# A change to a kernel

A Trainium2 kernel in raw Bass. Each change is traced through the code before it is run; then its result is given, and at the end why.

## The inputs

From the reference program:

~~~python
D_MODEL = 1024
BATCH = 1
SEQ = 128
DEPTH = 2
DEC_BATCH = 1
DEC_SEQ = 256
PAST_LEN = 128
GRID_W = 64
N_HEADS = 8
N_KV_HEADS = 2
HEAD_DIM = 64
GQA_GROUP = N_HEADS // N_KV_HEADS
AXIS_ROPE_DIM = HEAD_DIM // 2
ROPE_THETA = 10000.0
Q_BLOCK = 128
ATT_Q = N_HEADS * HEAD_DIM
ATT_KV = N_KV_HEADS * HEAD_DIM
CONV_CH = 512
CONV_K = 31
FOURIER_GROUPS = 4
FOURIER_GROUP_CH = 128
FOURIER_CH = FOURIER_GROUPS * FOURIER_GROUP_CH
SGU_GROUPS = 4
SGU_GROUP_CH = 128
SGU_CH = SGU_GROUPS * SGU_GROUP_CH
CHUNK = 128
FFN_DIM = 2816
N_SUBLAYERS = 3
N_MOD = 3 * N_SUBLAYERS
EVEN_IN = ATT_Q + 2 * ATT_KV + 2 * CONV_CH
EVEN_OUT = ATT_Q + CONV_CH
ODD_IN = FOURIER_CH + 2 * SGU_CH
ODD_OUT = FOURIER_CH + SGU_CH
N_EVEN = (DEPTH + 1) // 2
N_ODD = DEPTH // 2
RMS_EPS = 1e-6
LN_EPS = 1e-5
kernel_name = 'hybrid_diffusion_prefix_trunk_step'
_drawn_inputs = setup_inputs
def setup_inputs(seed: int = 0) -> dict:
    key = jax.random.key(seed)
    ks = jax.random.split(key, 25)
    def nrm(k, shape, s):
        return jax.random.normal(k, shape, jnp.float32) * s
    return {
        'x_prompt': nrm(ks[0], (BATCH, SEQ, D_MODEL), 1.0),
        'x_sample': nrm(ks[1], (DEC_BATCH, DEC_SEQ, D_MODEL), 1.0),
        'cache_k': nrm(ks[2], (DEC_BATCH, N_EVEN, PAST_LEN, N_KV_HEADS, HEAD_DIM), 1.0),
        'cache_v': nrm(ks[3], (DEC_BATCH, N_EVEN, PAST_LEN, N_KV_HEADS, HEAD_DIM), 1.0),
        'c': nrm(ks[4], (DEC_BATCH, D_MODEL), 1.0),
        'c_ctx': nrm(ks[5], (D_MODEL,), 1.0),
        'w_mod': nrm(ks[6], (DEPTH, D_MODEL, N_MOD * D_MODEL), 0.3 * D_MODEL ** -0.5),
        'b_mod': nrm(ks[7], (DEPTH, N_MOD * D_MODEL), 0.01),
        'norm_g': 1.0 + nrm(ks[8], (DEPTH, N_SUBLAYERS, D_MODEL), 0.05),
        'ffn_w_in': nrm(ks[9], (DEPTH, 2, D_MODEL, 2 * FFN_DIM), D_MODEL ** -0.5),
        'ffn_w_out': nrm(ks[10], (DEPTH, 2, FFN_DIM, D_MODEL), FFN_DIM ** -0.5),
        'ev_w_in': nrm(ks[11], (N_EVEN, D_MODEL, EVEN_IN), D_MODEL ** -0.5),
        'ev_w_out': nrm(ks[12], (N_EVEN, EVEN_OUT, D_MODEL), EVEN_OUT ** -0.5),
        'q_norm_g': 1.0 + nrm(ks[13], (N_EVEN, HEAD_DIM), 0.05),
        'k_norm_g': 1.0 + nrm(ks[14], (N_EVEN, HEAD_DIM), 0.05),
        'conv_w': nrm(ks[15], (N_EVEN, CONV_K, CONV_CH), CONV_K ** -0.5),
        'conv_b': nrm(ks[16], (N_EVEN, CONV_CH), 0.01),
        'conv_norm_g': 1.0 + nrm(ks[17], (N_EVEN, CONV_CH), 0.05),
        'conv_norm_b': nrm(ks[18], (N_EVEN, CONV_CH), 0.01),
        'od_w_in': nrm(ks[19], (N_ODD, D_MODEL, ODD_IN), D_MODEL ** -0.5),
        'od_w_out': nrm(ks[20], (N_ODD, ODD_OUT, D_MODEL), ODD_OUT ** -0.5),
        'sgu_norm_g': 1.0 + nrm(ks[21], (N_ODD, SGU_CH), 0.05),
        'sgu_norm_b': nrm(ks[22], (N_ODD, SGU_CH), 0.01),
        'sgu_w': nrm(ks[23], (N_ODD, SGU_GROUPS, CHUNK, CHUNK), CHUNK ** -0.5),
        'sgu_b': 1.0 + nrm(ks[24], (N_ODD, SGU_GROUPS, CHUNK), 0.01),
    }
def setup_inputs(seed=0):
    import zlib
    import numpy as np
    out = dict(_drawn_inputs(seed))
    spreads = {}
    factors = {'cache_k': 8.0,
     'cache_v': 8.0,
     'b_mod': 3.836,
     'q_norm_g': 8.0,
     'conv_b': 8.0,
     'conv_norm_g': 8.0,
     'conv_norm_b': 8.0,
     'sgu_norm_g': 8.0,
     'sgu_norm_b': 8.0,
     'sgu_b': 8.0}
    for name, (base, spread) in spreads.items():
        noise = np.random.default_rng([zlib.crc32(name.encode()), seed]).standard_normal(out[name].shape)
        drawn = base * np.exp(spread * noise) if base else spread * noise
        out[name] = __import__('jax').numpy.asarray(drawn.astype(out[name].dtype))
    for name, factor in factors.items():
        out[name] = (out[name] * factor).astype(out[name].dtype)
    return out
~~~

## The kernel

This version passes the check below. Parts that the changes do not touch are left out, as marked.

~~~python
from contextlib import ExitStack
import numpy as np
import concourse.bass as bass
import concourse.mybir as mybir
FP32 = mybir.dt.float32
F32R = mybir.dt.float32r
ALU = mybir.AluOpType
ACT = mybir.ActivationFunctionType
AX = mybir.AxisListType
P = 128
D_MODEL, CTX, LAT, PAST = 1024, 128, 256, 128
TOK = CTX + LAT
TT = TOK // P
SEGS = [(0, 0, CTX), (1, CTX, TOK)]
KT = D_MODEL // P
FFN = 2816
FT = FFN // P
# ... lines 18 to 21 left out
CT = CONV_CH // P
# ... lines 23 to 28 left out
N_SUB = 6
# ... lines 30 to 34 left out
RING = 4
MRING = 5
TRING = 6
STEP_TILES = [1, 2, 1, 2]
UNIT = 2048
HALF = UNIT // 2
FFN_OUT_UNITS = FT // 2
# ... lines 42 to 44 left out
UNIT0 = [sum(_sizes[:i]) for i in range(6)]
UNITS = sum(_sizes)
PAIR = 2 * P
PAIR_TILES = 2
# ... lines 49 to 61 stand in the diff
COND_ROWS = 32
A_BMOD, A_NORM_G, A_ROWS = 0, MODT, MODT + N_SUB * KT
B_BMOD, B_CONV_B = 0, MODT
B_CN_G, B_CN_B, B_SN_G, B_SN_B = (B_CONV_B + CT * i for i in range(1, 5))
# ... lines 66 to 68 left out
F_CH, F_LAT, F_CTX, F_N = 0, 2 * P, 2 * P + 4 * LAT, 2 * P + 4 * LAT + 2 * P
def shape_constants():
    ident = np.eye(P, dtype=np.float32)
# ... lines 72 to 87 left out
    return (ident, np.ascontiguousarray(rope, dtype=np.float32), np.ascontiguousarray(fourier, dtype=np.float32))
def weight_units(ffn_w_in, ffn_w_out, ev_w_in, ev_w_out, od_w_in, od_w_out):
# ... lines 90 to 98 left out
        layer, which = FFN_OF[s]
# ... lines 100 to 105 left out
    tiles = [(a0, a0 + CT), (4, 5), (0, 1), (2, 3), (a0 + 1, a0 + CT + 1), (a0 + 2, a0 + CT + 2), (a0 + 3, a0 + CT + 3)]
# ... lines 107 to 123 left out
def build(nc, cache_k, cache_v, c, c_ctx, sgu_w, sgu_b, k_ident, k_rope, k_fourier, w_units, w_pairs, w_rows,
          x_cols, cond_cols, cols_a, cols_b, conv_cols, y_cols, new_cache_k, new_cache_v):
    ctx = ExitStack()
    with ctx:
        def sb(name, shape, dt=FP32, stack=ctx):
            return stack.enter_context(nc.sbuf_tensor(name, shape, dt))
        def sem(name):
            return ctx.enter_context(nc.semaphore(name))
# ... lines 132 to 134 left out
        w_lo = sb("w_lo", [P, RING, UNIT], F32R)
        w_hi = sb("w_hi", [P, RING, UNIT], F32R)
        m_raw = sb("m_raw", [P, MRING, UNIT])
        x = sb("x", [P, KT, TOK])
        a_hi = sb("a_hi", [P, KT, TOK], F32R)
        a_lo = sb("a_lo", [P, KT, TOK], F32R)
        ident = sb("ident", [P, P])
        ones = sb("ones", [P, P])
        ones_mean = sb("ones_mean", [P, P])
        eps = sb("eps", [P, 1])
# ... lines 145 to 153 left out
        m_shift = sb("m_shift", [P, N_SUB, KT, 2])
        m_scale = sb("m_scale", [P, N_SUB, KT, 2])
        m_gate = sb("m_gate", [P, N_SUB, KT, 2])
        stat = sb("stat", [P, 32])
# ... lines 158 to 163 stand in the diff
        r.close()
        r = ExitStack()
        n_sq = sb("n_sq", [P, KT, TOK], stack=r)
# ... lines 167 to 172 stand in the diff
        tap_diag = sb("tap_diag", [P, DIAGS, P], stack=r)
        padded = sb("padded", [P, CT, PAD_N], stack=r)
        conv = sb("conv", [P, CT, CONV_N], stack=r)
        e_sig = sb("e_sig", [P, 2, TOK], stack=r)
        qk = sb("qk", [P, QT + 1, TOK], stack=r)
        qk_sq = sb("qk_sq", [P, QT + 1, TOK], stack=r)
# ... lines 179 to 198 left out
        o_v = sb("o_v", [P, CT, TOK], stack=r)
# ... lines 200 to 202 left out
        o_vn = sb("o_vn", [P, TT, CONV_CH], stack=r)
# ... lines 204 to 209 left out
        ps = ctx.enter_context(nc.psum_tensor("ps", [P, 8, 512], FP32))
        raw_in = [sem(f"raw_in{i}") for i in range(RING)]
        hi_done = sem("hi_done")
        lo_done = sem("lo_done")
        unit_done = sem("unit_done")
# ... lines 215 to 229 left out
        x_ready = sem("x_ready")
        y_done = sem("y_done")
        half_ready = sem("half_ready")
        sq_done, stat_done, root_done, rms_done, bc_done = (
            sem(n) for n in ("sq_done", "stat_done", "root_done", "rms_done", "bc_done"))
# ... lines 235 to 240 stand in the diff
        e_in, e_zero, sig_done, glu_done, conv_done = (
            sem(n) for n in ("e_in", "e_zero", "sig_done", "glu_done", "conv_done"))
# ... lines 243 to 256 left out
        conv_summed, v_summed = sem("conv_summed"), sem("v_summed")
        ln_added = sem("ln_added")
        o_in, o_copied, o_t, o_tc, o_z_done, o_z_copied, o_sgu, o_bias, o_four = (
# ... lines 260 to 277 left out
        def _(sp):
            def load_unit(u, i=0):
                sp.wait_ge(unit_done, u + 1 + RING * i)
                sp.dma_start(w_raw[:, slot(u), :].unsqueeze(1),
                             w_units[bass.ds(u + i * RING, 1)].rearrange("u p n -> p u n")).then_inc(raw_in[slot(u)], 16)
            def load_pair(k):
                sp.dma_start(first_pair(k), w_pairs[k]).then_inc(pair_in[k], 16)
            def load_tile(n, i=0):
                sp.wait_ge(tile_used, n + 1 + sum(STEP_TILES) * i)
                sp.dma_start(mod_rows(n % TRING).unsqueeze(1),
                             w_rows[bass.ds(n + sum(STEP_TILES) * i, 1)].rearrange("t p n -> p t n")
                             ).then_inc(tile_in[n % TRING], 16)
            def load_ffn(s):
                u0, n = UNIT0[s], TILE0[s]
                if s == 0:
# ... lines 293 to 302 left out
                    sp.wait_ge(mod_used, MRING)
                    for cnd, src in enumerate((c_ctx.unsqueeze(0), c)):
                        sp.dma_start(cond_row(cnd), src.to_broadcast([P, D_MODEL])).then_inc(rows_in, 16)
                else:
                    load_unit(u0)
                    load_unit(u0 + 1)
                    load_unit(u0 + 2)
                for _ in range(TILES_BEFORE[s]):
# ... lines 311 to 326 stand in the diff
                        load_tile(n)
                        n += 1
            sp.dma_start(cond_raw[:], cond_cols).then_inc(cond_in, 16)
            sp.dma_start(ident[:], k_ident).then_inc(const_in, 16)
            sp.dma_start(vec_a[:], cols_a).then_inc(vec_a_in, 16)
            for h in range(2):
                half = slice(h * KT // 2, (h + 1) * KT // 2)
                sp.dma_start(x[:, half, :], x_cols[:, half, :]).then_inc(x_in[h], 16)
# ... lines 335 to 340 left out
            for dst, src in ((rope[:], k_rope), (ck_nat[:], cache_k[0, 0].rearrange("t g d -> t (g d)")),
                             (v_nat[:, TT, :], cache_v[0, 0].rearrange("t g d -> t (g d)"))):
                sp.dma_start(dst, src).then_inc(e_in, 16)
            for n in range(5, M0_UNITS):
                load_unit(u + n)
            load_ffn(2)
            load_ffn(3)
            u = UNIT0[4]
            for j in range(M1_UNITS):
# ... lines 350 to 356 stand in the diff
                        sp.dma_start(bs[:, g, :], sgu_b[0, g:g + 1, :].to_broadcast([P, P])).then_inc(o_in, 16)
            load_ffn(5)
            for d in range(KT):
                sp.wait_ge(x_ready, KT * N_SUB + d + 1)
                sp.dma_start(y_cols[:, d, :], x[:, d, :]).then_inc(out_done, 16)
            sp.wait_ge(out_done, 16 * KT)
            sp.wait_ge(cache_out, 32)
        @block.gpsimd
        def _(pool):
            nc.gpsimd.memset(cond[:], 0.0).then_inc(setup, 1)
            nc.gpsimd.memset(ones[:], 1.0).then_inc(setup, 1)
# ... lines 368 to 377 stand in the diff
            pool.wait_ge(unit_done, RING + UNIT0[1])
            pool.wait_ge(a_ready, 2 * KT)
# ... lines 380 to 385 left out
            def add_channel_squares(m, sq):
                for j in range(1, CT):
# ... lines 388 to 390 left out
                    nc.gpsimd.tensor_tensor(sq[:, 0, :], sq[:, 0, :], sq[:, j, :], ALU.add).then_inc(ln_added, 1)
            add_channel_squares(0, qk_sq)
# ... lines 393 to 399 stand in the diff
                    pool.wait_ge(v_summed, j - 1)
                nc.gpsimd.tensor_tensor(o_vn[:, 0, 0:TOK], o_v[:, 0, :] if j == 1 else o_vn[:, 0, 0:TOK], o_v[:, j, :],
                                        ALU.add).then_inc(v_summed, 1)
# ... lines 403 to 407 left out
        def _(act):
# ... lines 409 to 414 left out
            def split(u, i=0):
                act.wait_ge(raw_in[slot(u)], 16 * (u // RING + 1) + 16 * i)
                act.wait_ge(unit_done, u + 1 + RING * i)
                nc.scalar.activation(w_hi[:, slot(u), :], w_raw[:, slot(u), :], ACT.Copy).then_inc(hi_done, 1)
            def preload(n, func):
                nc.scalar.activation(warm[:, n:n + 1], ones[:, 0:1], func)
            def norm_stats(n):
                preload(n, ACT.Sqrt)
                for d in range(KT):
                    pieces = [(0, TOK)]
                    if n and d == KT - 1:
                        act.wait_ge(half_ready, n)
                        pieces = [(0, CTX), (CTX, TOK)]
                    for lo, hi in pieces:
                        if lo or len(pieces) == 1:
                            act.wait_ge(x_ready, KT * n + d + 1)
                        ins = nc.scalar.activation(n_sq[:, d, lo:hi], x[:, d, lo:hi], ACT.Square)
                    ins.then_inc(sq_done, 1)
                act.wait_ge(stat_done, n + 1)
                nc.scalar.activation(stat[:, 4:4 + TT], ps[:, 0, 0:TT], ACT.Sqrt, scale=1.0 / D_MODEL,
                                     bias=eps[:]).then_inc(root_done, 1)
            def norm(n, d0=0, d1=KT):
                for d in range(d0, d1):
                    for cnd, lo, hi in SEGS:
# ... lines 439 to 446 stand in the diff
                    act.wait_ge(unit_done, RING + u0 + t + 1 + RING * i)
                    act.wait_ge(h_ready, FT * f + t + 1 + RING * i)
                    nc.scalar.activation(glu[:, 0, :], ps[:, 2 * b, 0:TOK], ACT.Silu).then_inc(silu_done, 1)
# ... lines 450 to 457 stand in the diff
                split(u0 + FT + 2)
                ahead = min(FFN_UNITS - FT - 2, UNITS - (u0 + FT + 3))
                with act.Fori(0, ahead // RING) as i:
                    for b in range(RING):
                        split(u0 + FT + 3 + b, i)
# ... lines 463 to 484 left out
            def tap_diags(k0, k1):
                for k in range(k0, k1):
                    if k >= DIAGS + LAST_DVE_TAPS:
                        act.wait_ge(tap_used, k - DIAGS - LAST_DVE_TAPS + 1)
                    nc.scalar.activation(tap_diag[:, k % DIAGS, :], ident[:], ACT.Copy,
                                         scale=conv_wt[:, CT - 1, k:k + 1]).then_inc(diag_ready, 1)
# ... lines 491 to 552 left out
            for m in range(PAIR_STEPS):
# ... lines 554 to 558 left out
                for h in range(2):
                    n = 2 * m + h
                    ins = nc.scalar.activation(probs(m)[:, h, 0:width(m)], ps[:, SCORE_BANK[m % 2] + h, 0:width(m)], ACT.Exp,
                                               bias=smaxn[:, n:n + 1], scale=stat_row[:, n:n + 1], accum_out=ssum[:, n:n + 1])
# ... lines 563 to 568 left out
                for h in range(2):
                    n = 2 * m + h
                    ins = nc.scalar.activation(probs(m)[:, h, 0:width(m)], probs(m)[:, h, 0:width(m)], ACT.Copy,
                                               scale=srec[:, n:n + 1])
# ... lines 573 to 589 left out
            for j in range(CT):
                act.wait_ge(ln_y, j + 1)
                nc.scalar.activation(qk[:, j, :], qk_sq[:, j, :], ACT.Silu, bias=vec_b[:, B_CN_B + j:B_CN_B + j + 1],
                                     scale=vec_b[:, B_CN_G + j:B_CN_G + j + 1]).then_inc(ln_out, 1)
                act.wait_ge(ln_out, j + 1)
                nc.scalar.activation(a_hi[:, QT + j, :], qk[:, j, :], ACT.Copy).then_inc(mix_hi, 1)
            split(u + 10)
# ... lines 597 to 612 stand in the diff
                    n = 2 * j + h
                    dst = (o_v, o_f, o_u)[n // CT][:, n % CT, :]
                    nc.scalar.activation(dst, ps[:, O_BANK[j] + h, 0:TOK], ACT.Copy).then_inc(o_copied, 1)
                if j == 2:
                    for k in range(CT):
                        act.wait_ge(ln_xc, CT + k + 1)
                        nc.scalar.activation(o_sq[:, k, :], o_v[:, k, :], ACT.Square).then_inc(ln_sq, 1)
# ... lines 620 to 622 left out
            for j in range(CT):
                act.wait_ge(ln_y, CT + j + 1)
                nc.scalar.activation(o_v[:, j, :], o_sq[:, j, :], ACT.Identity, bias=vec_b[:, B_SN_B + j:B_SN_B + j + 1],
                                     scale=vec_b[:, B_SN_G + j:B_SN_G + j + 1]).then_inc(ln_out, 1)
# ... lines 627 to 636 left out
            for g in range(CT):
                act.wait_ge(o_four, g + 1)
                for _, lo, hi in SEGS:
                    nc.scalar.activation(a_hi[:, g, lo:hi], ps[:, 4 + g, lo:hi], ACT.Copy,
                                         scale=float((hi - lo) * P) ** -0.5).then_inc(mix_hi, 1)
            for g in range(CT):
                act.wait_ge(o_bias, g + 1)
                nc.scalar.activation(a_hi[:, CT + g, :], o_sq[:, g, :], ACT.Copy).then_inc(mix_hi, 1)
# ... lines 645 to 652 stand in the diff
            self_n = [0]
            def mark(ins):
                ins.then_inc(dve_self, 1)
                self_n[0] += 1
                return self_n[0]
            def split(u, i=0):
                dve.wait_ge(hi_done, u + 1 + RING * i)
                nc.vector.tensor_tensor(w_lo[:, slot(u), :], w_raw[:, slot(u), :], w_hi[:, slot(u), :].bitcast(FP32),
                                        ALU.subtract).then_inc(lo_done, 1)
# ... lines 662 to 671 left out
            def mod_tile(n, i=0):
                step = sum(STEP_TILES)
# ... lines 674 to 682 left out
            def bias(s, which):
# ... lines 684 to 702 left out
            def residual(s, d):
                for cnd, lo, hi in SEGS:
                    ins = nc.vector.scalar_tensor_tensor(x[:, d, lo:hi], ps[:, d, lo:hi], m_gate[:, s, d, cnd:cnd + 1],
                                                         x[:, d, lo:hi], ALU.mult, ALU.add)
                    if d == KT - 1 and cnd == 0:
                        ins.then_inc(half_ready, 1)
                ins.then_inc(x_ready, 1)
            def inverse_rms(n):
                dve.wait_ge(root_done, n + 1)
# ... lines 712 to 719 stand in the diff
                for cnd, lo, hi in SEGS:
                    dve.wait_ge(a_hi_done, 2 * (KT * n + d) + cnd + 1)
                    ins = nc.vector.scalar_tensor_tensor(a_lo[:, d, lo:hi], n_full[:, d, lo:hi],
                                                         m_shift[:, n, d, cnd:cnd + 1],
                                                         a_hi[:, d, lo:hi].bitcast(FP32), ALU.add, ALU.subtract)
                ins.then_inc(a_ready, 1)
            def norm(n):
                scaled(n, 0)
                low(n, 0)
                for d in range(1, KT + 1):
                    if d < KT:
# ... lines 731 to 738 stand in the diff
                    dve.wait_ge(silu_done, FT * f + t + 1 + RING * i)
                    nc.vector.tensor_tensor(glu[:, 0, :], glu[:, 0, :], ps[:, 2 * b + 1, 0:TOK],
                                            ALU.mult).then_inc(prod_done, 1)
                    dve.wait_ge(h_hi_done, FT * f + t + 1 + RING * i)
                    nc.vector.tensor_tensor(h_lo[:, bass.ds(t + RING * i, 1), :], glu[:],
                                            h_hi[:, bass.ds(t + RING * i, 1), :].bitcast(FP32),
# ... lines 745 to 764 stand in the diff
                    for _ in range(tiles):
                        mod_tile(n)
                        n += 1
                if s < 5:
                    modulation_in(s + 1)
# ... lines 770 to 781 stand in the diff
            dve.sem_inc(h_ready, 1)
            dve.wait_ge(const_in, 16)
            nc.vector.tensor_reduce(mod_pick[:], ident[:].rearrange("p (a b) -> p b a", a=4)[:, 0:2, :], axis=AX.X,
                                    op=ALU.add).then_inc(pick_ready, 1)
# ... lines 786 to 788 left out
            dve.sem_inc(x_ready, KT // 2)
# ... lines 790 to 918 left out
            at = {1: 9, 2: 0, last: 0}
# ... lines 920 to 969 left out
            for j in range(CT):
                nc.vector.tensor_tensor(qk_sq[:, j, :].rearrange("p (a b) -> p a b", a=TT),
                                        qk[:, j, :].rearrange("p (a b) -> p a b", a=TT),
                                        ps[:, 1:1 + TT, TOK:], ALU.mult).then_inc(ln_y, 1)
            for j in range(CT):
                mix_low(QT + j, qk[:, j, :])
            split(u + 10)
# ... lines 977 to 999 stand in the diff
            split(u + 6)
            layer_norm_scale(1, ps[:, 5, 0:TT], o_diag)
            split(u + 7)
            dve.wait_ge(ln_bc, 2)
            for j in range(CT):
                nc.vector.tensor_tensor(o_sq[:, j, :], o_v[:, j, :], ps[:, 4, 0:TOK], ALU.mult).then_inc(ln_y, 1)
# ... lines 1006 to 1014 left out
            for g in range(CT):
# ... lines 1016 to 1020 left out
                dve.wait_ge(o_copied, 12)
                nc.vector.tensor_tensor(o_sq[:, g, :], o_sq[:, g, :], o_u[:, g, :], ALU.mult).then_inc(o_bias, 1)
            for g in range(CT):
                dve.wait_ge(mix_hi, 2 * QT + 2 * CT + g + 1)
                nc.vector.tensor_tensor(a_lo[:, CT + g, :], o_sq[:, g, :], a_hi[:, CT + g, :].bitcast(FP32),
                                        ALU.subtract).then_inc(mix_ready, 1)
            modulation_gate(4)
            split(u + 9)
# ... lines 1029 to 1042 stand in the diff
            mm = nc.tensor.matmul
            def three(out, whi, wlo, mhi, mlo, start, stop):
                mm(out, whi, mhi, start=start, stop=False)
                mm(out, whi, mlo, start=False, stop=False)
# ... lines 1047 to 1082 stand in the diff
                    pe.wait_ge(part_copied, k - 1)
                for t in range(KT):
                    j = t % 4
                    ins = mm(ps[32 * j:32 * j + 32, SUM_BANK[k % 2], 0:PAIR], cond[:, t, :],
# ... lines 1087 to 1095 left out
            def token_sums(out, src, k, last):
                for tt in range(TT):
                    ins = mm(out[:, tt:tt + 1], src[:, tt * P:(tt + 1) * P], ones[:, 0:1], start=(k == 0 and tt == 0),
                             stop=last, skip_group_check=True)
                return ins
# ... lines 1101 to 1121 left out
            def norm(n):
                norm_sums(n)
                keep_busy(BUSY_SUMS)
                norm_spread(n)
                keep_busy(BUSY_SPREAD)
            def ffn(s):
# ... lines 1128 to 1136 stand in the diff
                def out_unit(u, t, i, first=False):
                    pe.wait_ge(lo_done, RING + u + 1 + RING * i)
                    for h in range(2):
                        fm = bass.ds(2 * t + h + 2 * RING * i, 1)
                        mhi, mlo = h_hi[:, fm, :], h_lo[:, fm, :]
                        for d in (4, 5, 6, 7, 0, 1, 2, 3) if first else range(KT):
                            if first and h == 0 and d % 2 == 0:
                                pe.wait_ge(prod_done, RING + FT * f + FT - {4: 3, 6: 2, 0: 1, 2: 0}[d])
# ... lines 1145 to 1150 left out
                rounds = (FFN_OUT_UNITS - 2) // RING
# ... lines 1152 to 1164 left out
            def proj_out(u, kt0, d0, last, ready, order=range(4), beside={}):
                pe.wait_ge(lo_done, RING + u + 1)
                for n, d in enumerate(order):
                    for k in range(4):
                        if n == 0:
                            pe.wait_ge(mix_ready, ready + k + 1)
                        at = k * 4 + d
# ... lines 1172 to 1179 left out
            def proj_out_by_row(u, kt0, d0, ready):
                pe.wait_ge(lo_done, RING + u + 1)
                for k in range(4):
                    pe.wait_ge(mix_ready, ready + k + 1)
                    for d in range(4):
                        at = k * 4 + d
# ... lines 1186 to 1210 left out
            for k in range(KT):
                if k + 2 < KT:
                    mod_sums(k + 2)
                pe.wait_ge(a_ready, k + 1)
# ... lines 1215 to 1218 left out
                    mod_columns(k + 2)
            first_tile(1, KT - 2)
            first_tile(1, KT - 1)
# ... lines 1222 to 1228 stand in the diff
                pe.wait_ge(qk_sq_done, (j + 1) % (QT + 1) + 1)
                for tt in range(TT):
                    n = 2 * (TT * j + tt)
                    ins = mm(ps[:, 6, n:n + 2], qk_sq[:, j, tt * P:(tt + 1) * P], pick_half[:], start=True, stop=True)
# ... lines 1233 to 1287 left out
            def scores(m):
                j, tt = m // TT, m % TT
# ... lines 1290 to 1307 left out
            def values(m):
                j, tt = m // TT, m % TT
                tiles = [0] if tt == 0 else [1, 2, 3]
# ... lines 1311 to 1347 left out
            def spread_beside():
                pe.wait_ge(ln_diag, 1)
                for tt in range(TT):
                    ins = mm(ps[:, 1 + tt, TOK:], ones[:], e_diag[:, tt, :], start=False, stop=False, skip_group_check=True)
                ins.then_inc(ln_bc, 1)
            proj_out(u + 7, 0, 0, False, 0, (2, 3, 1, 0), {0: means_beside})
            pe.wait_ge(ln_xc, CT)
            proj_out(u + 8, 0, 4, False, 0, (1, 2, 3, 0), {0: variances_beside, 1: spread_beside})
# ... lines 1356 to 1369 stand in the diff
            in_unit(u + 4, O_BANK[4])
            variances(1, o_sq, 5)
            pe.wait_ge(o_copied, 6)
            in_unit(u + 5, O_BANK[5])
# ... lines 1374 to 1376 left out
            for n in range(2 * TT):
                tt, h = n // 2, n % 2
# ... lines 1379 to 1398 left out
            for g in range(CT):
# ... lines 1400 to 1403 left out
                for cs in range(2):
                    z = slice(g * 2 * P + cs * P, g * 2 * P + (cs + 1) * P)
                    for lt in range(2):
                        at = F_LAT + (2 * lt + cs) * LAT
# ... lines 1408 to 1411 left out
            for g in range(CT):
                for tt in range(TT):
                    ins = mm(ps[:, g, tt * P:(tt + 1) * P], o_vn[:, tt, g * P:(g + 1) * P], ws_t[:, g, :], start=True, stop=True)
                ins.then_inc(o_sgu, 1)
            proj_out(u + 6, 0, 4, False, 2 * QT)
            pe.wait_ge(o_bias, CT)
# ... lines 1418 to 1424 stand in the diff
O_BANK = [0, 2, 6, 0, 2, 6]
O_ZBANK = [0, 1, 2, 3, 5, 0]
O_VBANK = [7, 1, 2]
GLU_BANK = [0, 2, 4, 6]
QKV_BANK = {1: 2, 2: 4, 3: 0}
# ... lines 1430 to 1435 stand in the diff
PAIR_STEPS = QT * TT
SUM_BANK = [6, 4]
BC_BANK = [(5, 5), (4, 5)]
# ... lines 1439 to 1470 left out
~~~

## The check

Each version is built for the chip and then run in the instruction-level simulator with its race detector on. The run must end, and the outputs must be finite and agree with the reference within bounds. A version can fail by a data race, a semaphore race, a deadlock, NaN or inf, wrong values, a read of memory that it has not written, or a refusal by the build. The simulator fills memory that was never written with NaN and refuses most reads of bytes that still belong to an earlier tile.

## Change 1, to the kernel above

~~~diff
--- before.py
+++ after.py
@@ -49,13 +49,14 @@
 LOOPS = (FT - 2) // RING
 FIRST_TILES = KT * PAIR_TILES
 MOD_TILES = 2 * MODT - FIRST_TILES
-TILES_BEFORE = {0: 3, 2: 0, 3: 0, 5: 2}
-TILE_LOOPS = {0: LOOPS, 2: LOOPS, 3: LOOPS, 5: 1}
-TILES_OUT = {0: [2] * 7 + [1, 0, 0], 2: [1, 1] + [0] * 8, 3: [2] * 5 + [0] * 5, 5: [0] * 10}
+TILES_BEFORE = {0: 3, 2: 0, 3: 0, 5: 0}
+ROUNDS = {0: [(LOOPS, True)], 2: [(1, False), (LOOPS - 1, True)], 3: [(1, False), (LOOPS - 1, True)],
+          5: [(1, False), (1, True), (LOOPS - 2, False)]}
+TILES_OUT = {0: [2] * 7 + [1, 0, 0], 2: [2] * 4 + [0] * 6, 3: [2] * 8 + [0] * 2, 5: [1, 1] + [0] * 8}
 TILE0, _t = {}, 0
 for _s in (0, 2, 3, 5):
     TILE0[_s] = _t
-    _t += TILES_BEFORE[_s] + sum(STEP_TILES) * TILE_LOOPS[_s] + sum(TILES_OUT[_s])
+    _t += TILES_BEFORE[_s] + sum(STEP_TILES) * sum(r for r, tiles in ROUNDS[_s] if tiles) + sum(TILES_OUT[_s])
 assert _t == MOD_TILES and len(STEP_TILES) == RING and sum(STEP_TILES) % TRING == 0
 LAYER_PAIRS = MODT // PAIR_TILES
 FFN_OF = {0: (0, 0), 2: (0, 1), 3: (1, 0), 5: (1, 1)}
@@ -158,6 +159,7 @@
         stat_row = sb("stat_row", [P, 32])
         warm = sb("warm", [P, 16])
         glu = sb("glu", [P, 1, TOK])
+        n_rms = sb("n_rms", [P, TOK])
         r = ExitStack()
         h_hi = sb("h_hi", [P, FT, TOK], F32R, r)
         h_lo = sb("h_lo", [P, FT, TOK], F32R, r)
@@ -167,6 +169,11 @@
         n_acc = sb("n_acc", [P, TOK], stack=r)
         n_full = sb("n_full", [P, KT, TOK], stack=r)
         p_raw = sb("p_raw", [P, KT - MRING, UNIT], stack=r)
+        r.close()
+        r = ExitStack()
+        sb("h_hi_room", [P, FT, TOK], F32R, r)
+        xt_hi = sb("xt_hi", [P, KT, TOK + 2], F32R, r)
+        xt_lo = sb("xt_lo", [P, KT, TOK + 2], F32R, r)
         r.close()
         r = ExitStack()
         e_diag = sb("e_diag", [P, TT, P], stack=r)
@@ -235,6 +242,7 @@
         full_done, a_hi_done, a_ready = sem("full_done"), sem("a_hi_done"), sem("a_ready")
         dve_self = sem("dve_self")
         acc_done = sem("acc_done")
+        xt_hi_done, xt_ready, rms_copied, raw_scaled = (sem(n) for n in ("xt_hi_done", "xt_ready", "rms_copied", "raw_scaled"))
         silu_done, h_hi_done = sem("silu_done"), sem("h_hi_done")
         prod_done, h_ready = sem("prod_done"), sem("h_ready")
         out_done = sem("out_done")
@@ -311,16 +319,15 @@
                     load_tile(n)
                     n += 1
                 done = 0
-                for rounds, with_tiles in ((TILE_LOOPS[s], True), (LOOPS - TILE_LOOPS[s], False)):
-                    if rounds:
-                        with sp.Fori(0, rounds) as i:
-                            for b in range(RING):
-                                load_unit(u0 + 3 + RING * done + b, i)
-                                if with_tiles:
-                                    for t in range(STEP_TILES[b]):
-                                        load_tile(n + sum(STEP_TILES[:b]) + t, i)
-                        done += rounds
-                n += sum(STEP_TILES) * TILE_LOOPS[s]
+                for rounds, with_tiles in ROUNDS[s]:
+                    with sp.Fori(0, rounds) as i:
+                        for b in range(RING):
+                            load_unit(u0 + 3 + RING * done + b, i)
+                            if with_tiles:
+                                for t in range(STEP_TILES[b]):
+                                    load_tile(n + sum(STEP_TILES[:b]) + t, i)
+                    done += rounds
+                    n += sum(STEP_TILES) * rounds * with_tiles
                 for j, tiles in enumerate(TILES_OUT[s]):
                     load_unit(u0 + FT + 1 + j)
                     for _ in range(tiles):
@@ -350,7 +357,7 @@
                 load_unit(u + j)
                 if j == 3:
                     sp.wait_ge(a_ready, 5 * KT)
-                    sp.wait_ge(unit_done, RING + u)
+                    sp.wait_ge(unit_done, RING + u + 2)
                     for dst, src in ((fourier[:], k_fourier), (ws_nat[:], sgu_w[0].rearrange("g p q -> p g q"))):
                         sp.dma_start(dst, src).then_inc(o_in, 16)
                     for g in range(CT):
@@ -368,10 +375,10 @@
             nc.gpsimd.memset(ones_mean[:], 1.0 / CONV_CH).then_inc(setup, 1)
             nc.gpsimd.memset(eps[:], RMS_EPS).then_inc(setup, 1)
             def add_squares(n):
-                for d in range(1, ADDED):
+                for d in range(1, ADDED if n == 1 else KT):
                     pool.wait_ge(sq_done, KT * n + d + 1)
                     if n > 1 or d > 1:
-                        pool.wait_ge(acc_done, (ADDED - 1) * (n - 1) + d - 1)
+                        pool.wait_ge(acc_done, SUMMED[n - 1] + d - 1)
                     first = n_sq[:, 0, :] if d == 1 else n_acc[:]
                     nc.gpsimd.tensor_tensor(n_acc[:], first, n_sq[:, d, :], ALU.add).then_inc(acc_done, 1)
             add_squares(1)
@@ -393,7 +400,7 @@
             pool.wait_ge(ln_added, CT - 1)
             for n in range(2, 5):
                 add_squares(n)
-            pool.wait_ge(acc_done, (ADDED - 1) * 4)
+            pool.wait_ge(acc_done, SUMMED[4])
             for j in range(1, CT):
                 pool.wait_ge(o_copied, j + 1)
                 if j > 1:
@@ -439,8 +446,42 @@
                         act.wait_ge(full_done, 2 * (KT * n + d) + cnd + 1)
                         nc.scalar.activation(a_hi[:, d, lo:hi], n_full[:, d, lo:hi], ACT.Identity,
                                              bias=m_shift[:, n, d, cnd:cnd + 1]).then_inc(a_hi_done, 1)
+            def raw_norm(n, u0):
+                preload(n, ACT.Sqrt)
+                act.wait_ge(x_ready, KT * n + 1)
+                nc.scalar.activation(xt_hi[:, :, TOK:], m_shift[:, n], ACT.Copy).then_inc(xt_hi_done, 1)
+                def high(d):
+                    act.wait_ge(x_ready, KT * n + d + 1)
+                    for cnd, lo, hi in SEGS:
+                        ins = nc.scalar.activation(xt_hi[:, d, lo:hi], x[:, d, lo:hi], ACT.Copy,
+                                                   scale=m_scale[:, n, d, cnd:cnd + 1])
+                    ins.then_inc(xt_hi_done, 1)
+                def square(d):
+                    act.wait_ge(x_ready, KT * n + d + 1)
+                    nc.scalar.activation(n_sq[:, d, :], x[:, d, :], ACT.Square).then_inc(sq_done, 1)
+                for work, d in ((high, 0), (square, 0), (square, 1), (high, 1), (square, 2), (square, 3), (high, 2), (square, 4),
+                                (square, 5), (square, 6), (high, 3), (square, 7), (high, 4), (high, 5), (high, 6)):
+                    work(d)
+                act.wait_ge(stat_done, n + 1)
+                nc.scalar.activation(stat[:, 4:4 + TT], ps[:, SUM_BANK_RAW, 0:TT], ACT.Sqrt, scale=1.0 / D_MODEL,
+                                     bias=eps[:]).then_inc(root_done, 1)
+                high(7)
+                split(u0 + 2)
+                act.wait_ge(bc_done, 4 + n - 1)
+                nc.scalar.activation(n_rms[:], ps[:, BC_BANK_RAW, 0:TOK], ACT.Copy).then_inc(rms_copied, 1)
+                split(u0 + 3)
+                norm(n)
             def ffn(s):
                 u0, f = UNIT0[s], FFN_AT[s]
+                def raw_step(t):
+                    act.wait_ge(raw_scaled, RAW_AT[s] + t + 1)
+                    act.wait_ge(h_ready, FT * f + t + 1)
+                    for cnd, lo, hi in SEGS:
+                        at = V_COLS + 4 * t + cnd
+                        ins = nc.scalar.activation(glu[:, 0, lo:hi], n_sq[:, 4 + t, lo:hi], ACT.Silu, bias=stat[:, at:at + 1])
+                    ins.then_inc(silu_done, 1)
+                    act.wait_ge(prod_done, RING + FT * f + t + 1)
+                    nc.scalar.activation(h_hi[:, t, :], glu[:, 0, :], ACT.Copy).then_inc(h_hi_done, 1)
                 def step(t, b, i):
                     if u0 + t:
                         split(u0 + t + 2, i)
@@ -450,8 +491,12 @@
                     act.wait_ge(prod_done, RING + FT * f + t + 1 + RING * i)
                     nc.scalar.activation(h_hi[:, bass.ds(t + RING * i, 1), :], glu[:],
                                          ACT.Copy).then_inc(h_hi_done, 1)
-                step(0, 0, 0)
-                step(1, 1, 0)
+                if s:
+                    raw_step(0)
+                    raw_step(1)
+                else:
+                    step(0, 0, 0)
+                    step(1, 1, 0)
                 with act.Fori(0, LOOPS) as i:
                     for b in range(RING):
                         step(2 + b, (2 + b) % RING, i)
@@ -597,16 +642,19 @@
             split(u + 11)
             split(u + 12)
             act.wait_ge(cache_out, 32)
-            norm_stats(2)
-            norm(2)
+            raw_norm(2, UNIT0[2])
             ffn(2)
-            norm_stats(3)
-            norm(3)
+            raw_norm(3, UNIT0[3])
             ffn(3)
-            norm_stats(4)
-            norm(4)
             u = UNIT0[4]
-            for j in range(6):
+            raw_norm(4, u)
+            for j in range(CT):
+                act.wait_ge(raw_scaled, RAW_AT[4] + j + 1)
+                for cnd, lo, hi in SEGS:
+                    at = V_COLS + 2 * j + cnd
+                    ins = nc.scalar.activation(o_v[:, j, lo:hi], o_v[:, j, lo:hi], ACT.Identity, bias=stat[:, at:at + 1])
+                ins.then_inc(o_copied, 1)
+            for j in range(2, 6):
                 split(u + j + 2)
                 act.wait_ge(unit_done, RING + u + j + 1)
                 for h in range(2):
@@ -645,8 +693,7 @@
             split(u + 9)
             split(u + 10)
             split(u + 11)
-            norm_stats(5)
-            norm(5)
+            raw_norm(5, UNIT0[5])
             ffn(5)
         @block.vector
         def _(dve):
@@ -712,8 +759,12 @@
                 nc.vector.reciprocal(stat[:, 8:8 + TT], stat[:, 4:4 + TT]).then_inc(rms_done, 1)
             def scaled(n, d):
                 for cnd, lo, hi in SEGS:
-                    dve.wait_ge(bc_done, 2 * n + (cnd + 1 if n else 2))
-                    nc.vector.scalar_tensor_tensor(n_full[:, d, lo:hi], ps[:, BC_BANK[min(n, 1)][cnd], lo:hi],
+                    if n < 2:
+                        dve.wait_ge(bc_done, 2 * n + (cnd + 1 if n else 2))
+                    else:
+                        dve.wait_ge(rms_copied, n - 1)
+                    root = n_rms[:, lo:hi] if n >= 2 else ps[:, BC_BANK[n][cnd], lo:hi]
+                    nc.vector.scalar_tensor_tensor(n_full[:, d, lo:hi], root,
                                                    m_scale[:, n, d, cnd:cnd + 1], x[:, d, lo:hi],
                                                    ALU.mult, ALU.mult).then_inc(full_done, 1)
             def low(n, d):
@@ -731,8 +782,56 @@
                         scaled(n, d)
                     if d >= 2:
                         low(n, d - 1)
+            def raw_low(n, d):
+                dve.wait_ge(xt_hi_done, (KT + 1) * (n - 2) + d + 2)
+                for cnd, lo, hi in SEGS:
+                    ins = nc.vector.scalar_tensor_tensor(xt_lo[:, d, lo:hi], x[:, d, lo:hi], m_scale[:, n, d, cnd:cnd + 1],
+                                                         xt_hi[:, d, lo:hi].bitcast(FP32), ALU.mult, ALU.subtract)
+                ins.then_inc(xt_ready, 1)
+            def raw_boundary(n, update):
+                for d in range(KT):
+                    update(d)
+                    if d == 1:
+                        dve.wait_ge(xt_hi_done, (KT + 1) * (n - 2) + 1)
+                        nc.vector.tensor_tensor(xt_lo[:, :, TOK:], m_shift[:, n], xt_hi[:, :, TOK:].bitcast(FP32), ALU.subtract)
+                        raw_low(n, 0)
+                for d in range(1, 6):
+                    raw_low(n, d)
+                inverse_rms(n)
+                raw_low(n, 6)
+                raw_low(n, 7)
+            def raw_norm(n, u0):
+                split(u0 + 2)
+                scaled(n, 0)
+                for d in range(1, KT + 1):
+                    if d == KT // 2:
+                        split(u0 + 3)
+                    if d < KT:
+                        scaled(n, d)
+                    low(n, d - 1)
+                dve.wait_ge(unit_done, RING + u0 + 2)
+                return mark(nc.vector.tensor_copy(stat[:, V_COLS:V_COLS + 8].rearrange("p (a b) -> p a b", a=4),
+                                                  ps[:, 0:4, TOK:TOK + 2]))
             def ffn(s):
                 u0, f, n = UNIT0[s], FFN_AT[s], TILE0[s]
+                def raw_steps():
+                    shifts = raw_norm(s, u0)
+                    for t in range(2):
+                        nc.vector.tensor_tensor(n_sq[:, 4 + t, :], ps[:, 2 * t, 0:TOK], n_rms[:], ALU.mult).then_inc(raw_scaled, 1)
+                    ups = [mark(nc.vector.tensor_tensor(n_sq[:, 6 + t, :], ps[:, 2 * t + 1, 0:TOK], n_rms[:], ALU.mult))
+                           for t in range(2)]
+                    dve.wait_ge(dve_self, shifts)
+                    for t in range(2):
+                        dve.wait_ge(dve_self, ups[t])
+                        dve.wait_ge(silu_done, FT * f + t + 1)
+                        for cnd, lo, hi in SEGS:
+                            at = V_COLS + 4 * t + 2 + cnd
+                            ins = nc.vector.scalar_tensor_tensor(glu[:, 0, lo:hi], n_sq[:, 6 + t, lo:hi], stat[:, at:at + 1],
+                                                                 glu[:, 0, lo:hi], ALU.add, ALU.mult)
+                        ins.then_inc(prod_done, 1)
+                        dve.wait_ge(h_hi_done, FT * f + t + 1)
+                        nc.vector.tensor_tensor(h_lo[:, t, :], glu[:, 0, :], h_hi[:, t, :].bitcast(FP32),
+                                                ALU.subtract).then_inc(h_ready, 1)
                 def step(t, b, i, tiles):
                     if u0 + t:
                         split(u0 + t + 2, i)
@@ -745,20 +844,21 @@
                                             ALU.subtract).then_inc(h_ready, 1)
                     for tile in tiles:
                         mod_tile(tile, i)
-                step(0, 0, 0, [])
-                if s == 0:
+                if s:
+                    raw_steps()
+                else:
+                    step(0, 0, 0, [])
                     dve.wait_ge(silu_rows, 2)
-                step(1, 1, 0, range(n, n + TILES_BEFORE[s]))
+                    step(1, 1, 0, range(n, n + TILES_BEFORE[s]))
                 n += TILES_BEFORE[s]
                 done = 0
-                for rounds, with_tiles in ((TILE_LOOPS[s], True), (LOOPS - TILE_LOOPS[s], False)):
-                    if rounds:
-                        with dve.Fori(0, rounds) as i:
-                            for b in range(RING):
-                                at = n + sum(STEP_TILES[:b])
-                                step(2 + RING * done + b, (2 + b) % RING, i, range(at, at + STEP_TILES[b] * with_tiles))
-                        done += rounds
-                n += sum(STEP_TILES) * TILE_LOOPS[s]
+                for rounds, with_tiles in ROUNDS[s]:
+                    with dve.Fori(0, rounds) as i:
+                        for b in range(RING):
+                            at = n + sum(STEP_TILES[:b])
+                            step(2 + RING * done + b, (2 + b) % RING, i, range(at, at + STEP_TILES[b] * with_tiles))
+                    done += rounds
+                    n += sum(STEP_TILES) * rounds * with_tiles
                 for j, tiles in enumerate(TILES_OUT[s]):
                     if u0 + FT + 2 + j < UNITS:
                         split(u0 + FT + 2 + j)
@@ -770,12 +870,17 @@
                 modulation_gate(s)
                 if s < 5:
                     split(u0 + FFN_UNITS + 1)
-                for d in range(KT):
+                def update(d):
                     if d < KT - 1:
                         dve.wait_ge(y_done, (KT - 1) * f + M_Y[s] + d + 1)
                     else:
                         dve.wait_ge(unit_done, RING + u0 + FFN_UNITS)
                     residual(s, d)
+                if s in (2, 3):
+                    raw_boundary(s + 1, update)
+                else:
+                    for d in range(KT):
+                        update(d)
             dve.sem_inc(lo_done, RING)
             dve.sem_inc(tile_used, TRING)
             dve.sem_inc(prod_done, RING)
@@ -977,23 +1082,19 @@
             split(u + 11)
             split(u + 12)
             modulation_in(2)
-            for d in range(KT):
+            def mixed(d):
                 if d % 4 < 3:
                     dve.wait_ge(y_done, (KT - 1) + (d // 4) * 3 + d % 4 + 1)
                 else:
-                    dve.wait_ge(unit_done, RING + u + 10 + d // 4)
+                    dve.wait_ge(unit_done, RING + UNIT0[1] + 10 + d // 4)
                 residual(1, d)
-            inverse_rms(2)
-            norm(2)
+            raw_boundary(2, mixed)
             ffn(2)
-            inverse_rms(3)
-            norm(3)
             ffn(3)
-            inverse_rms(4)
-            norm(4)
             u = UNIT0[4]
-            split(u + 2)
-            split(u + 3)
+            raw_norm(4, u)
+            for j in range(CT):
+                nc.vector.tensor_tensor(o_v[:, j, :], ps[:, j, 0:TOK], n_rms[:], ALU.mult).then_inc(raw_scaled, 1)
             split(u + 4)
             layer_norm(1, o_v, o_v, o_sq, [0, CTX])
             split(u + 5)
@@ -1029,14 +1130,13 @@
             split(u + 10)
             split(u + 11)
             modulation_in(5)
-            for d in range(KT):
+            def mixed_again(d):
                 if d % 4 < 3:
                     dve.wait_ge(y_done, 3 * (KT - 1) + 6 + (d // 4) * 3 + d % 4 + 1)
                 else:
                     dve.wait_ge(unit_done, RING + u + 9 + d // 4)
                 residual(4, d)
-            inverse_rms(5)
-            norm(5)
+            raw_boundary(5, mixed_again)
             ffn(5)
         @block.tensor
         def _(pe):
@@ -1047,36 +1147,47 @@
                 return mm(out, wlo, mhi, start=False, stop=stop)
             def tile_of(w, u, n):
                 return w[:, slot(u), n * P:(n + 1) * P]
-            def in_unit(u, banks, i=0, within={}):
+            def in_unit(u, banks, i=0, within={}, n=None):
                 pe.wait_ge(lo_done, RING + u + 1 + RING * i)
                 for k in range(KT):
+                    if n:
+                        pe.wait_ge(a_ready, KT * n + k + 1)
                     if k in within:
                         within[k]()
                     for h in range(2):
                         ins = three(ps[:, banks + h, 0:TOK], tile_of(w_hi, u, h * KT + k), tile_of(w_lo, u, h * KT + k),
                                     a_hi[:, k, :], a_lo[:, k, :], k == 0, k == KT - 1)
                 ins.then_inc(unit_done, 1)
-            def first_units(u, banks, n, together=True):
-                if not together:
-                    for k in range(KT):
-                        pe.wait_ge(a_ready, KT * n + k + 1)
-                        if k == 0:
-                            pe.wait_ge(lo_done, RING + u + 1)
-                        for h in range(2):
-                            ins = three(ps[:, banks[0] + h, 0:TOK], tile_of(w_hi, u, h * KT + k),
-                                        tile_of(w_lo, u, h * KT + k), a_hi[:, k, :], a_lo[:, k, :], k == 0, k == KT - 1)
-                    ins.then_inc(unit_done, 1)
-                    return
+            def first_unit(u, banks, n):
+                for k in range(KT):
+                    pe.wait_ge(a_ready, KT * n + k + 1)
+                    if k == 0:
+                        pe.wait_ge(lo_done, RING + u + 1)
+                    for h in range(2):
+                        ins = three(ps[:, banks + h, 0:TOK], tile_of(w_hi, u, h * KT + k),
+                                    tile_of(w_lo, u, h * KT + k), a_hi[:, k, :], a_lo[:, k, :], k == 0, k == KT - 1)
+                ins.then_inc(unit_done, 1)
+            def raw_units(u, n):
                 for m in range(2):
                     pe.wait_ge(lo_done, RING + u + m + 1)
+                pe.wait_ge(x_ready, KT * n + 4)
                 for k in range(KT):
-                    pe.wait_ge(a_ready, KT * n + k + 1)
+                    pe.wait_ge(xt_ready, KT * (n - 2) + k + 1)
                     for m in range(2):
                         for h in range(2):
-                            ins = three(ps[:, banks[m] + h, 0:TOK], tile_of(w_hi, u + m, h * KT + k),
-                                        tile_of(w_lo, u + m, h * KT + k), a_hi[:, k, :], a_lo[:, k, :], k == 0, k == KT - 1)
+                            ins = three(ps[:, 2 * m + h, 0:TOK + 2], tile_of(w_hi, u + m, h * KT + k),
+                                        tile_of(w_lo, u + m, h * KT + k), xt_hi[:, k, :], xt_lo[:, k, :], k == 0, k == KT - 1)
                         if k == KT - 1:
                             ins.then_inc(unit_done, 1)
+                    if k == 1:
+                        pe.wait_ge(acc_done, SUMMED[n])
+                        token_sums(ps[:, SUM_BANK_RAW, :], n_acc[:], 0, True).then_inc(stat_done, 1)
+                    if k == 2:
+                        pe.wait_ge(rms_done, n + 1)
+                        for tt in range(TT):
+                            ins = mm(ps[:, BC_BANK_RAW, tt * P:(tt + 1) * P], stat[:, 8 + tt:9 + tt].to_broadcast([P, P]),
+                                     ident[:], start=True, stop=True)
+                        ins.then_inc(bc_done, 1)
             def mod_sums(k):
                 pe.wait_ge(pair_in[k], 16)
                 if k >= 2:
@@ -1128,9 +1239,11 @@
                 u0, f = UNIT0[s], FFN_AT[s]
                 def step(t, i):
                     pe.wait_ge(prod_done, FT * f + t + 1 + RING * i)
-                    in_unit(u0 + t, 2 * (t % RING), i)
+                    if s and t == 3:
+                        pe.wait_ge(rms_copied, s - 1)
+                    in_unit(u0 + t, 2 * (t % RING), i, n=s if t == 2 else None)
                 if s:
-                    first_units(u0, (0, 2), s)
+                    raw_units(u0, s)
                 with pe.Fori(0, LOOPS) as i:
                     for b in range(RING):
                         step(2 + b, i)
@@ -1222,7 +1335,7 @@
             ffn(0)
             norm(1)
             u = UNIT0[1]
-            first_units(u, GLU_BANK, 1, False)
+            first_unit(u, GLU_BANK[0], 1)
             in_unit(u + 1, QKV_BANK[1])
             in_unit(u + 2, QKV_BANK[2])
             def qk_sums(j):
@@ -1356,14 +1469,12 @@
             pe.wait_ge(ln_y, CT)
             proj_out_by_row(u + 9, 4, 0, QT)
             proj_out(u + 10, 4, 4, True, QT)
-            norm(2)
             ffn(2)
-            norm(3)
             ffn(3)
-            norm(4)
             u = UNIT0[4]
-            first_units(u, O_BANK, 4)
-            in_unit(u + 2, O_BANK[2])
+            raw_units(u, 4)
+            pe.wait_ge(rms_copied, 3)
+            in_unit(u + 2, O_BANK[2], n=4)
             pe.wait_ge(v_summed, CT - 1)
             means(o_vn[:, 0, 0:TOK], [0, CTX])
             in_unit(u + 3, O_BANK[3])
@@ -1418,7 +1529,6 @@
             proj_out(u + 7, 0, 0, False, 2 * QT)
             proj_out(u + 8, 4, 0, True, 3 * QT)
             proj_out(u + 9, 4, 4, True, 3 * QT)
-            norm(5)
             ffn(5)
 FFN_AT = {0: 0, 2: 1, 3: 2, 5: 3}
 M_Y = {0: 0, 2: 6, 3: 6, 5: 12}
@@ -1430,6 +1540,10 @@
 BC_BANK_K = 7
 SWAP_BANKS = [(0, 2, 0), (2, 4, 1), (4, 5, 2)]
 ADDED = KT - 2
+SUMMED = [0, ADDED - 1] + [ADDED - 1 + (KT - 1) * n for n in range(1, 5)]
+SUM_BANK_RAW, BC_BANK_RAW = 6, 7
+RAW_AT = {2: 0, 3: 2, 4: 4, 5: 8}
+V_COLS = 16
 BUSY_OPENING = 22
 IDLE_BANK, BUSY_SUMS, BUSY_SPREAD = 1, 2, 6
 SCORE_BANK = [4, 2]
~~~

### Trace

1. Hunks in order.
- Constants: `ROUNDS` replaces `TILE_LOOPS`; new `TILES_BEFORE`, `TILES_OUT`.
- Buffers: `n_rms` (1536 B), and `xt_hi`/`xt_lo` in the reused region behind `h_hi_room`.
- Four semaphores: `xt_hi_done`, `xt_ready`, `rms_copied`, `raw_scaled`.
- SP: loops over `ROUNDS`; the fourier loads wait for `unit_done` RING+u+2.
- Pool: `add_squares` covers all KT from n=2, counted with `SUMMED`.
- ACT: `raw_norm`, `raw_step`, and the section-4 copy of `o_v`.
- DVE: `scaled` reads `n_rms`; `raw_low`, `raw_boundary`, `raw_norm`, `raw_steps`.
- PE: `raw_units` on banks 0-3, 6 and 7; `in_unit` gains `n`; `norm(2..5)` calls removed.
- Tail: `SUMMED`, `RAW_AT`, `V_COLS`, bank names.

2. Do the tile totals agree? With MODT=72, KT=8, PAIR_TILES=2, MOD_TILES is 144-16=128. FT=22 gives LOOPS=5. s=0: 3+30+15=48. s=2: 24+8=32. s=3: 24+16=40. s=5: 6+2=8. The sum is 128, and each s keeps its old total, so the tiles behind every `modulation_gate(s)` and `modulation_in(s+1)` are still finished before the call. `ROUNDS` sums to 5 for each s. SP and DVE both advance `n` by 6 only on tiled rounds. In a tiled round of s=2, 3 or 5 SP loads unit u0+7+b and then its tiles, while DVE splits u0+8+b before using them, so neither waits backwards. Closed.

3. Bytes of the shared region. `h_hi` is 0..33792, `h_lo` 33792..67584. `n_sq` is 0..12288, `n_acc` up to 13824, `n_full` up to 26112. `xt_hi` is 33792..46144 and `xt_lo` 46144..58496, so they lie over `h_lo` tiles 0 to 16 and touch none of the norm buffers. The region does not grow; only `n_rms` adds 1536 B. The full total cannot be formed, because declarations are left out.

4. Does ACT write `xt_hi` while PE still reads `h_lo`? `raw_norm(3)` first waits `x_ready` 25, given by `residual(2, 0)`, which follows the first `y_done` of the final output work. With eleven output units, the last one reads h tiles 20 and 21. `xt` ends inside tile 16 and `n_full` at tile 16. The lines that shape the final units are left out, but even two units merged at the end would read only tiles 18..21. TensorE matmuls complete in program order, as the Trainium skill's TensorE page states, so earlier reads are over.

5. For n=2 and n=5 the same bytes hold attention, convolution or SGU buffers. The first `x_ready` follows the projection's `y_done`, which needs the mixed inputs in `a_hi`/`a_lo`. Those producers are earlier on DVE and ACT, and `act.wait_ge(cache_out, 32)` still precedes `raw_norm(2)`. Some buffer positions are left out; the printed chain covers their last uses.

6. `raw_boundary` against ACT, n=2. After updates 0 and 1 DVE waits `xt_hi_done` 1, then 2 for `raw_low(2,0)`. ACT gives 1 for the shift columns and 2 for `high(0)`, both needing only `x_ready` 17. `high(d)` gives d+2, nine per n, matching `(KT + 1) * (n - 2) + d + 2`. ACT's further squares need later updates, which DVE does before `raw_low` 1. `high(6)` comes before the `stat_done` wait, so `raw_low` 1..5 can finish.

7. Can the root calculation circle? PE waits `xt_ready` 2 and `acc_done` SUMMED[2]=12 for the sums: five adds at n=1, seven at n=2. Pool gets squares 0..7 from ACT before ACT stops. `stat_done` 3 frees ACT, `root_done` 3 frees `inverse_rms`, and `rms_done` 3 frees PE after k=2. DVE's `raw_low` 6 and 7 follow, the latter needing `high(7)`, which ACT does right after the root. `SUMMED` is [0,5,12,19,26,33], so Pool's waits for n=3 and n=4 start at 12 and 19, and its later wait is 26. No cycle.

8. `bc_done` had reached 4 after norms 0 and 1; raw adds one each, so ACT's `4 + n - 1` is 5, 6, 7, 8. `rms_copied` is n-1. `raw_scaled` gains 2, 2, 4, 2, matching starts 0, 2, 4, 8.

9. PSUM. Banks 0..3 are written only after `x_ready` KT*n+4, so residuals 0..3 have read them. DVE still reads 4..7, other banks. The sums in bank 6 wait for all squares, thus residual 7, and bank 7 follows. Unit u0+2 then uses 4 and 5, also free. Unit u0+3 uses 6 and 7 behind `pe.wait_ge(rms_copied, s - 1)`. For t=4, `prod_done` FT*f+5 includes the initial RING, so product 0 must be done; DVE has by then copied the shift columns and drained banks 0..3. In section 4, unit u+2 on 6 and 7 has the same `rms_copied` wait; reuse of 0 waits `v_summed`, which rests on all four new `o_copied`.

10. Is the accumulation disturbed by sums issued between k=1 and k=2? `start=True` there touches bank 6, and after k=2 bank 7. The zero region is one bank, so the groups in banks 0..3 keep their bits. Bank 7's three starts address separate columns and never accumulate. Width TOK+2=386 fits 512.

11. Shift and value indexing. `ps[:, 0:4, TOK:TOK + 2]` gives 8 values in `stat` 16..23 as 2*bank+cnd. Gate t is bank 2t: V_COLS+4t+cnd. Up is bank 2t+1: +2. Section 4 uses bank j: +2j. The result is rms*(W x scale)+W shift, the same normed projection. The broadcast matmul against `ident` places token roots along columns.

12. Is the new `stat` read safe? DVE waits its own `dve_self` mark before using the columns as scalars, which removes the stale same-engine read that the VectorE page warns of. ACT reads them after `raw_scaled`, from a later instruction on DVE's FIFO queue. `raw_low` rereads `x` only behind ACT's `high(d)`. `ups[t]` covers `n_sq` 6 and 7.

13. `raw_steps` writes `h_lo` 0 and 1 over `xt_hi`. Does PE still read it? `dve.wait_ge(unit_done, RING + u0 + 2)` comes before, so both raw units are finished. `n_sq` 4..7 are rewritten after `rms_copied`, which depends on the whole Pool sum. Later `h_hi` 4..7 writes follow the products of t=0 and t=1. `glu` alternates through `silu_done`, `prod_done`, `h_hi_done`, `h_ready` as before.

14. Splits: u0+2 and u0+3 move into `raw_norm` on ACT and DVE, and `raw_step` has none; step 2 resumes with u0+4. Units u0 and u0+1 are split earlier: FFN splits end at u0+34 with FFN_UNITS=33. ACT splits u0+3 before `norm(n)`, so DVE's split at d=4 is met. `in_unit` for u0+2 waits `a_ready` per k, replacing the waits removed with `first_units`.

15. Section 4: `o_copied` reaches 4, then 6 after j=2 and 12 after j=5, as old readers need. SP's fourier loads wait `a_ready` 40 and both raw units, so neither `n_full` nor `xt` is still read. SP has already issued unit u+3, so the wait cannot starve the raw stage.

16. Operand legality: ACT scale and bias pointers are [P,1] in SBUF; the DVE operations take at most one PSUM tensor; Pool touches SBUF only. The riskiest new access is `xt` over `h_lo`; it is closed by `x_ready` on entry and by `unit_done` RING+u0+2 on exit. No fault remains from printed lines; left-out buffer positions and the space total carry the residual risk. The forecast is a pass.

Verdict before the run: it passes the check (chance of passing: 80 in 100).

### Result

The version passed the check. It also gave the right result on a Trainium2 chip.

## Why change 1 passed

A near version failed with a data race:

~~~text
RaceCondition: Single-core race (core 0)
WRITE(o_vn) without proper synchronization with prior op READ(n_rms) which is DVE instruction #1020, but this WRITE is only synchronized with DVE instructions through #1018.
Prior Instruction I-4378 : DVE TensorTensor out=[dt.float32@o_v_set+1152:[[1536, 128], [1, 384]]] in=[dt.float32@ps_set+1536:[[4096, 128], [1, 384]], dt.float32@n_rms_set:[[384, 128], [1, 384]]] op=AluOpType.mult  update:S[raw_scaled]++1
[cut]
~~~

From that version to this one:

~~~diff
--- before.py
+++ after.py
@@ -160,4 +160,5 @@
         warm = sb("warm", [P, 16])
         glu = sb("glu", [P, 1, TOK])
+        n_rms = sb("n_rms", [P, TOK])
         r = ExitStack()
         h_hi = sb("h_hi", [P, FT, TOK], F32R, r)
@@ -168,5 +169,4 @@
         n_acc = sb("n_acc", [P, TOK], stack=r)
         n_full = sb("n_full", [P, KT, TOK], stack=r)
-        n_rms = sb("n_rms", [P, TOK], stack=r)
         p_raw = sb("p_raw", [P, KT - MRING, UNIT], stack=r)
         r.close()
~~~

The easiest place to break was where `n_rms` lives. The near version declared it with `stack=r`, right after `n_full`, in the region that other stages reuse. There its bytes overlapped `o_vn`.

In section 4 DVE reads it in `nc.vector.tensor_tensor(o_v[:, j, :], ps[:, j, 0:TOK], n_rms[:], ALU.mult).then_inc(raw_scaled, 1)`. The message's read has ps offset 1536, which is 3 x 512, so it is the j=3 trip. Pool then starts its sums into `o_vn[:, 0, 0:TOK]` after `pool.wait_ge(o_copied, j + 1)` with j=1, that is after two copies. ACT makes copy j only after `raw_scaled` for j, so two copies prove only the multiplies j=0 and j=1. The message agrees: synchronized through #1018, while the read is #1020. The writer is likely that Pool sum; the printed message cuts it off.

This version declares `n_rms = sb("n_rms", [P, TOK])` on the main stack, before the reused region opens, so it shares no bytes with `o_vn` and the early Pool write needs no further wait. The deciding rule comes from the message and the code: a write to reused bytes must be ordered after their last read.

The trace in hindsight. The pass was reached, but the deciding place was touched in step 3, "only `n_rms` adds 1536 B": it has the right size and the private placement, yet never asks what sharing would have cost. Step 9's "`v_summed`, which rests on all four new `o_copied`" is right for the last sum; the first Pool sum needs only two.
Step 4's "`n_full` at tile 16" holds: `n_full` ends at byte 26112, which is exactly 17 tiles of 1536 B of `h_hi`, so tiles 0 to 16.
Steps 4, 5 and 16 rested on left-out lines for the output tail, buffer positions and space. The passed check settles the space doubt, in the build, and the race doubts for the simulator; the chip run gave right values.

To carry over. When a new buffer is read late in a stage, check whether it sits in a reused region, and whether the first later write there waits for the last read rather than for an earlier trip of the same loop.
